# A change to a kernel

A Trainium2 kernel in Tile. Each change is traced through the code before it is run; then its result is given, and at the end why.

## The inputs

From the reference program:

~~~python
D_MODEL = 1024
BATCH = 1
SEQ = 2048
DEPTH = 1
CHUNK = 64
D_MIX = 2 * D_MODEL
SSD_WIDTH = D_MIX // 2
SSD_HEAD_DIM = 64
SSD_HEADS = SSD_WIDTH // SSD_HEAD_DIM
SSD_GROUPS = 2
SSD_STATE = 128
SSD_CONV = 4
SSD_XBC = SSD_WIDTH + 2 * SSD_GROUPS * SSD_STATE
ML_WIDTH = D_MIX - SSD_WIDTH
ML_HEADS = 8
ML_HEAD_DIM = ML_WIDTH // ML_HEADS
ML_CONV = 4
IN_COLS = (SSD_WIDTH + SSD_XBC + SSD_HEADS) + (4 * ML_WIDTH + 2 * ML_HEADS)
MOE_GROUPS = 4
EXPERTS_PER_GROUP = 8
N_EXPERTS = MOE_GROUPS * EXPERTS_PER_GROUP
TOP_K = 2
D_EXPERT = D_MODEL // 2
EPS = 1e-6
STAB_INIT = -1e30
kernel_name = "hybrid_ssd_mlstm_hiermoe_block"
_drawn_inputs = setup_inputs
def setup_inputs(seed: int = 0) -> dict:
    key = jax.random.key(seed)
    ks = jax.random.split(key, 26)
    nrm = lambda k, s, sc: jax.random.normal(k, s, jnp.float32) * sc
    dt0 = jnp.exp(jax.random.uniform(ks[6], (DEPTH, SSD_HEADS), jnp.float32, math.log(1e-3), math.log(1e-1)))
    return {
        "x": jax.random.normal(ks[0], (BATCH, SEQ, D_MODEL), jnp.float32),
        "norm1_w": 1.0 + nrm(ks[1], (DEPTH, D_MODEL), 0.02),
        "w_in": nrm(ks[2], (DEPTH, D_MODEL, IN_COLS), D_MODEL ** -0.5),
        "ssd_conv_w": nrm(ks[3], (DEPTH, SSD_CONV, SSD_XBC), SSD_CONV ** -0.5),
        "ssd_conv_b": nrm(ks[4], (DEPTH, SSD_XBC), 0.02),
        "ssd_dt_bias": dt0 + jnp.log(-jnp.expm1(-dt0)),
        "ssd_a_log": jnp.log(jax.random.uniform(ks[5], (DEPTH, SSD_HEADS), jnp.float32, 1.0, 16.0)),
        "ssd_d": 1.0 + nrm(ks[7], (DEPTH, SSD_HEADS), 0.1),
        "ssd_norm_w": 1.0 + nrm(ks[8], (DEPTH, SSD_WIDTH), 0.02),
        "ml_conv_w": nrm(ks[9], (DEPTH, ML_CONV, 2 * ML_WIDTH), ML_CONV ** -0.5),
        "ml_conv_b": nrm(ks[10], (DEPTH, 2 * ML_WIDTH), 0.02),
        "ml_i_bias": nrm(ks[11], (DEPTH, ML_HEADS), 0.1),
        "ml_f_bias": 3.0 + 3.0 * jax.random.uniform(ks[12], (DEPTH, ML_HEADS), jnp.float32),
        "ml_norm_w": 1.0 + nrm(ks[13], (DEPTH, ML_WIDTH), 0.02),
        "w_out": nrm(ks[14], (DEPTH, D_MIX, D_MODEL), D_MIX ** -0.5),
        "norm2_w": 1.0 + nrm(ks[15], (DEPTH, D_MODEL), 0.02),
        "router_g_w": nrm(ks[16], (DEPTH, D_MODEL, MOE_GROUPS), D_MODEL ** -0.5),
        "router_g_b": nrm(ks[17], (DEPTH, MOE_GROUPS), 0.01),
        "router_e_w": nrm(ks[18], (DEPTH, D_MODEL, N_EXPERTS), D_MODEL ** -0.5),
        "router_e_b": nrm(ks[19], (DEPTH, N_EXPERTS), 0.01),
        "exp_w_gate": nrm(ks[20], (DEPTH, N_EXPERTS, D_MODEL, D_EXPERT), D_MODEL ** -0.5),
        "exp_w_up": nrm(ks[21], (DEPTH, N_EXPERTS, D_MODEL, D_EXPERT), D_MODEL ** -0.5),
        "exp_w_down": nrm(ks[22], (DEPTH, N_EXPERTS, D_EXPERT, D_MODEL), D_EXPERT ** -0.5),
        "norm_f_w": 1.0 + nrm(ks[23], (D_MODEL,), 0.02),
    }
def setup_inputs(seed=0):
    import zlib
    import numpy as np
    out = dict(_drawn_inputs(seed))
    spreads = {}
    factors = {'ssd_norm_w': 10.332,
     'ml_conv_b': 4.011,
     'ml_i_bias': 64.0,
     'ml_norm_w': 16.059,
     'router_g_b': 28.155,
     'router_e_b': 19.045,
     'norm_f_w': 8.469,
     'norm2_w': 4.923}
    for name, (base, spread) in spreads.items():
        noise = np.random.default_rng([zlib.crc32(name.encode()), seed]).standard_normal(out[name].shape)
        drawn = base * np.exp(spread * noise) if base else spread * noise
        out[name] = __import__('jax').numpy.asarray(drawn.astype(out[name].dtype))
    for name, factor in factors.items():
        out[name] = (out[name] * factor).astype(out[name].dtype)
    return out
~~~

## The kernel

This version passes the check below. Parts that the changes do not touch are left out, as marked.

~~~python
from contextlib import ExitStack
from itertools import chain, islice
import concourse.bass as bass
import concourse.tile as tile
from concourse import mybir
from concourse._compat import with_exitstack
F32 = mybir.dt.float32
F32R = mybir.dt.float32r
I32 = mybir.dt.int32
U32 = mybir.dt.uint32
AF = mybir.ActivationFunctionType
OP = mybir.AluOpType
PSUM = bass.MemoryType.PSUM
DRAM = bass.MemoryType.DRAM
D = 1024
S = 2048
T = 512
NB = S // T
L = 128
NC = T // L
KD = D // 128
SH = 16
MH = 8
NE = 32
ASIDE = (4, 5, 6, 7, 24, 25, 26, 27)
NG = 4
FE = 512
EPS = 1e-6
NEG = -1e30
Z0, X0, B0, DT0, Q0, K0, V0, O0, I0 = 0, 1024, 2048, 2560, 2576, 3600, 4624, 5648, 6672
KSCALE = 128 ** -0.5
# ... lines 32 to 37 stand in the diff
def bc(ap, shape):
    return ap.to_broadcast(shape)
@with_exitstack
def hybrid_block_kernel(ctx, tc, x, norm1_w, w_in, ssd_conv_w, ssd_conv_b, ssd_dt_bias, ssd_a_log,
                        ssd_d, ssd_norm_w, ml_conv_w, ml_conv_b, ml_i_bias, ml_f_bias, ml_norm_w,
                        w_out, norm2_w, router_g_w, router_g_b, router_e_w, router_e_b,
                        exp_w_gate, exp_w_up, exp_w_down, norm_f_w, out, nblk=NB, dbg=None):
    nc = tc.nc
    V, A, G, PE = nc.vector, nc.scalar, nc.gpsimd, nc.tensor
    dbg = dbg or {}
    consts = ctx.enter_context(tc.tile_pool(name="consts", bufs=1))
    dram = ctx.enter_context(tc.tile_pool(name="dram", bufs=1, space=DRAM))
    x1d = dram.tile([S, D], F32, name="x1d")
    rx, mx = ExitStack(), ExitStack()
    rt = rx.enter_context(tc.tile_pool(name="rt", bufs=1, side="right"))
    ps_s = ctx.enter_context(tc.tile_pool(name="ps_s", bufs=2, space=PSUM))
    ps_y = ctx.enter_context(tc.tile_pool(name="ps_y", bufs=2, space=PSUM))
    pers = mx.enter_context(tc.tile_pool(name="pers", bufs=1))
    hp = mx.enter_context(tc.tile_pool(name="hp", bufs=2))
    ring = mx.enter_context(tc.tile_pool(name="ring", bufs=6))
    blk = mx.enter_context(tc.tile_pool(name="blk", bufs=1))
    gcol = mx.enter_context(tc.tile_pool(name="gcol", bufs=2))
    wp = mx.enter_context(tc.tile_pool(name="wp", bufs=2))
    tmp = mx.enter_context(tc.tile_pool(name="tmp", bufs=2))
    ps_acc = mx.enter_context(tc.tile_pool(name="ps_acc", bufs=4, space=PSUM))
    def sc(shape, name):
        return ps_s.tile(shape, F32, name=name, tag="sc")
    def x_load(b):
        xt = []
        for i in range(4):
            if i % 2 == 0:
                xi = ring.tile([128, 2, D], F32, name="xi", tag="ring")
            nc.sync.dma_start(xi[:, i % 2, :], x[b * T + i * 128:b * T + i * 128 + 128, :])
            xt.append(xi[:, i % 2, :])
        return xt
    x0 = x_load(0)
    it = tmp.tile([128, 128], I32, name="it", tag="ta")
# ... lines 75 to 90 stand in the diff
    eio = consts.tile([128, NE], F32, name="eio")
    G.iota(eio, pattern=[[1, NE]], base=0, channel_multiplier=0, allow_small_or_imprecise_dtypes=True)
    gio = consts.tile([128, NE], F32, name="gio")
    G.iota(gio, pattern=[[1, NG], [0, NE // NG]], base=0, channel_multiplier=0,
           allow_small_or_imprecise_dtypes=True)
    tio = consts.tile([128, S // 128], F32, name="tio")
    G.iota(tio, pattern=[[128, S // 128]], base=0, channel_multiplier=1, allow_small_or_imprecise_dtypes=True)
    lst = dram.tile([NE * S, 8], I32, name="lst")
    ohs = consts.tile([128, NE], F32, name="ohs")
# ... lines 100 to 110 stand in the diff
    CW_S, CW_M, CB_S, CB_M, N1, NS, NM, N2 = 0, 48, 112, 124, 140, 148, 156, 164
    if True:
        rows = tmp.tile([128, 2, 128], F32, name="rows", tag="th", bufs=3)
        V.memset(rows, 0.0)
        def prow(at, src, n):
            r, j = at % 124, at // 124
            G.dma_start(rows[r:r + n, j, :], src)
        prow(CW_S, ssd_conv_w.rearrange("k (t p) -> (k t) p", p=128), 48)
        prow(CW_M, ml_conv_w.rearrange("k (t p) -> (k t) p", p=128), 64)
        prow(CB_S, ssd_conv_b.rearrange("o (t p) -> (o t) p", p=128), 12)
        prow(CB_M, ml_conv_b.rearrange("o (t p) -> (o t) p", p=128), 16)
        prow(N1, norm1_w.rearrange("o (t p) -> (o t) p", p=128), 8)
        prow(NS, ssd_norm_w.rearrange("o (t p) -> (o t) p", p=128), 8)
        prow(NM, ml_norm_w.rearrange("o (t p) -> (o t) p", p=128), 8)
        prow(N2, norm2_w.rearrange("o (t p) -> (o t) p", p=128), 8)
        for j, w in ((0, 124), (1, 48)):
            pp = sc([128, 128], "pp")
            PE.transpose(pp[:, :w], rows[:w, j, :], ident[:w, :w])
            V.tensor_copy(pcol[:, j * 124:j * 124 + w], pp[:, :w])
        V.tensor_scalar(pcol[:, 0:N1], pcol[:, 0:N1], 0.5, None, op0=OP.mult)
        V.tensor_scalar(pcol[:, NM:NM + 8], pcol[:, NM:NM + 8], 0.5, None, op0=OP.mult)
        def brow(dst, src):
            nc.sync.dma_start(dst, src.to_broadcast([128, src.shape[1]]))
        brow(gb[:, 0:16], ssd_dt_bias)
        brow(gb[:, 16:24], ml_i_bias)
        brow(gb[:, 24:32], ml_f_bias)
        brow(dco, ssd_d)
        brow(coef[:, 0:16], ssd_a_log)
        A.activation(coef[:, 0:16], coef[:, 0:16], AF.Exp)
        V.memset(coef[:, 16:24], 1.0)
        V.tensor_scalar(coef, coef, -1.0, None, op0=OP.mult)
        wgr = tmp.tile([128, KD, 32], F32, name="wgr", tag="cacc")
        w3 = w_in.rearrange("(k p) c -> p k c", p=128)
        nc.sync.dma_start(wgr[:, :, 0:16], w3[:, :, DT0:DT0 + 16])
        nc.sync.dma_start(wgr[:, :, 16:32], w3[:, :, I0:I0 + 16])
        for k in range(KD):
            n1 = pcol[:, N1 + k:N1 + k + 1]
            A.activation(wg[:, k, 0:32], wgr[:, k, :], AF.Copy, scale=n1)
            V.scalar_tensor_tensor(wg[:, k, 32:64], wgr[:, k, :], n1, wg[:, k, 0:32].bitcast(F32), op0=OP.mult,
# ... lines 150 to 154 left out
        for k in range(KD):
# ... lines 156 to 158 left out
        V.tensor_scalar(s, v.bitcast(I32), 1, None, op0=OP.arith_shift_right)
# ... lines 160 to 172 left out
    def rsqrt(pool, o, v, n):
        for _ in rsqrt_steps(pool, o, v, n):
            pass
    hist = pers.tile([128, 28, 3], F32, name="hist")
    G.memset(hist, 0.0)
    st = pers.tile([128, 2, T], F32, name="st")
    G.memset(st, 0.0)
    cst = pers.tile([128, MH, 129], F32, name="cst")
    G.memset(cst, 0.0)
    mlast = pers.tile([8, 1], F32, name="mlast")
# ... lines 183 to 185 left out
    br1 = pers.tile([128, T], F32R, name="br1")
    V.tensor_copy(br1, zro)
    br2 = pers.tile([64, T], F32R, name="br2")
    V.tensor_copy(br2, zro[0:64])
    def split(hi, lo, src, w=None):
# ... lines 191 to 197 left out
    def wpieces(w, r0, nk, c0, scale=None):
        for kp in range(nk // 2):
            raw = wp.tile([128, 2, T], F32, name="raw", tag="raw")
            a = r0 + kp * 256
            loads.append(nc.sync.dma_start(raw, w[a:a + 256, c0:c0 + T].rearrange("(k p) c -> p k c", p=128)))
# ... lines 203 to 208 left out
    def accs():
        return [ps_acc.tile([128, T], F32, name="acc", tag="acc") for _ in range(4)]
    def product(kind, w, r0, nk, c0, src, scale=None, side=iter(())):
        acc = accs()
        ps = wpieces(w, r0, nk, c0, scale)
        for k0 in range(0, nk, 2):
            two = [next(ps), next(ps)]
            for i in range(4):
# ... lines 217 to 226 left out
                with tc.issue_after(mm.ins):
                    next(side, None)
# ... lines 229 to 249 left out
        V.scalar_tensor_tensor(dest, t, 1.0, a, op0=OP.add, op1=OP.mult)
    def spaced(steps, first, every=1):
        for _ in range(first):
            yield
        for _ in steps:
            for _ in range(every):
                yield
    def whole(steps):
        for _ in steps:
            pass
    def h_prep(xt, hs):
# ... lines 261 to 263 left out
        two = [[hp.tile([128, 4, T], F32R, name=n, tag=n) for n in ("hh", "hl")] for q in range(2)]
        hs += [[t[:, k % 4, :] for t in two[k // 4]] for k in range(KD)]
        for i in range(4):
            junk = tmp.tile([128, T], F32, name="junk", tag="th", bufs=3)
            for n in range(2):
                A.activation(junk, xt[i][:, n * T:n * T + T], AF.Square, accum_out=ssq[:, i, n:n + 1])
        V.tensor_tensor(sst, ssq[:, :, 0], ssq[:, :, 1], op=OP.add)
        V.tensor_scalar(sst, sst, 1.0 / D, EPS, op0=OP.mult, op1=OP.add)
# ... lines 272 to 285 left out
    def gates1(hs, to):
        gp = ps_y.tile([64, T], F32, name="gp", tag="py")
        for k in range(KD):
            for n in range(2):
                PE.matmul(gp, wg[:, k, :], hs[k][n], start=k + n == 0, stop=k + n == KD)
# ... lines 291 to 295 left out
        for c in range(NC):
            PE.matmul(gt[:, c, :], gs[:, c * L:c * L + L], selg, start=True, stop=True)
        yield
        gg = gcol.tile([128, NC, 32], F32, name="gg")
        V.tensor_tensor(gg, gt, bc(gb[:, None, :], [128, NC, 32]), op=OP.add)
# ... lines 301 to 305 left out
        A.activation(sy, sy, AF.Exp, scale=-1.0)
        sd = rt.tile([128, NC, 24], F32, name="sd")
        V.tensor_scalar(sd, sy, 2.0, None, op0=OP.add)
        V.reciprocal(sd, sd)
        V.tensor_tensor(sy, sy, sd, op=OP.mult)
        V.tensor_tensor(sd, sy, sy, op=OP.mult)
        sq = rt.tile([128, NC, 24], F32, name="sq")
        V.tensor_scalar(sq, sd, 1.0 / 17, None, op0=OP.mult)
        for d in (15, 13, 11, 9, 7, 5, 3):
            V.scalar_tensor_tensor(sq, sq, 1.0 / d, sd, op0=OP.add, op1=OP.mult)
        V.scalar_tensor_tensor(sq, sq, 1.0, sy, op0=OP.add, op1=OP.mult)
        V.tensor_scalar(sa, sa, 0.0, None, op0=OP.max)
        dt = gcol.tile([128, NC, 24], F32, name="dt")
        V.scalar_tensor_tensor(dt, sq, 2.0, sa, op0=OP.mult, op1=OP.add)
        ad = gcol.tile([128, NC, 24], F32, name="ad")
        V.tensor_tensor(ad, dt, bc(coef[:, None, :], [128, NC, 24]), op=OP.mult)
        to += [gg, dt, ad]
    def gates2(gg, dt, ad, to):
        cp = sc([128, 2, NC * 24], "cp")
        adf = ad.rearrange("p c h -> p (c h)")
        PE.matmul(cp[:, 0, :], tri, adf, start=True, stop=True)
# ... lines 327 to 331 left out
        eacs = gcol.tile([128, NC, SH], F32, name="eacs")
        A.activation(eacs, cum[:, :, 0:16], AF.Exp)
        etot = gcol.tile([128, NC, SH], F32, name="etot")
        A.activation(etot, tot[:, :, 0:16], AF.Exp)
        dec = gcol.tile([128, NC, SH], F32, name="dec")
# ... lines 337 to 373 left out
    def route_half(n, x1, r, alloc):
# ... lines 375 to 379 left out
        for i in range(5):
            if i < 4:
                junk = alloc([128, T], F32, name="junk", tag="th", bufs=3)
                A.activation(junk, x1[:, i, n * T:n * T + T], AF.Square, accum_out=r["s2"][:, i, n:n + 1])
# ... lines 384 to 397 left out
    def route(b, r):
        sq = rt.tile([128, 4], F32, name="rsq")
# ... lines 400 to 402 left out
        V.tensor_tensor(sq, r["s2"][:, :, 0], r["s2"][:, :, 1], op=OP.add)
        V.tensor_scalar(sq, sq, 1.0 / D, EPS, op0=OP.mult, op1=OP.add)
        rsqrt(rt, r2, sq, 4)
# ... lines 406 to 418 left out
        V.tensor_reduce(pg, ge, axis=mybir.AxisListType.X, op=OP.add)
        V.reciprocal(pg, pg)
        em = rt.tile([128, 4, NE], F32, name="em", tag="em")
        V.tensor_tensor(em, bc(gio[:, None, :], [128, 4, NE]), bc(gi[:, :, None], [128, 4, NE]), op=OP.is_equal)
# ... lines 423 to 434 left out
        V.tensor_scalar(sm, ex, 1.0, None, op0=OP.add)
# ... lines 436 to 438 left out
        oh = rt.tile([128, 2, 4, NE], F32, name="oh")
        for n in range(2):
            V.tensor_tensor(oh[:, n], bc(eio[:, None, :], [128, 4, NE]), bc(ei[:, :, n:n + 1], [128, 4, NE]),
                            op=OP.is_equal)
        ob = rt.tile([128, 4, NE], F32, name="ob", tag="em")
        V.tensor_tensor(ob, oh[:, 0], oh[:, 1], op=OP.add)
        pre = rt.tile([128, 5, NE], F32, name="pre")
# ... lines 446 to 448 left out
        pr = sc([128, 4, NE], "pr")
# ... lines 450 to 454 left out
        for n in range(2):
            V.tensor_tensor(oh[:, n], oh[:, n], pr, op=OP.mult)
            V.tensor_reduce(rk[:, :, n], oh[:, n], axis=mybir.AxisListType.X, op=OP.add)
        sl = rt.tile([128, 4, 2], I32, name="sl")
        V.scalar_tensor_tensor(sl, ei, float(S), rk, op0=OP.mult, op1=OP.add)
        tk = tio[:, 4 * b:4 * b + 4]
        key = rt.tile([128, 4, 2], F32, name="key")
        V.tensor_scalar(key, rk, 256.0, float(NE), op0=OP.is_ge, op1=OP.mult)
        V.tensor_tensor(key, key, ei, op=OP.add)
        en = rt.tile([128, 4, 2, 8], I32, name="ent")
        G.memset(en, 0)
        ef = en.bitcast(F32)
# ... lines 467 to 470 left out
        V.tensor_copy(en[:, :, :, 0], bc(tk[:, :, None], [128, 4, 2]))
        V.tensor_copy(ef[:, :, :, 2], gt)
        V.tensor_copy(ef[:, :, :, 3], bc(r2[:, :, None], [128, 4, 2]))
        if b == nblk - 1:
            pc = sc([1, NE], "pcnt")
            PE.matmul(pc, ones[:, 0:1], ohs, start=True, stop=True)
            V.tensor_scalar(cnt[:, 0:NE], pc, 63.0, None, op0=OP.add)
            V.tensor_scalar(cnt[:, NE:2 * NE], pc, 127.0, None, op0=OP.add)
            V.tensor_reduce(cnt[:, 2 * NE:], cnt[:, NE:2 * NE], axis=mybir.AxisListType.X, op=OP.max)
            V.tensor_scalar(cnt[:, 0:NE], cnt[:, 0:NE], 6, None, op0=OP.arith_shift_right)
            V.tensor_scalar(cnt[:, NE:], cnt[:, NE:], 7, None, op0=OP.arith_shift_right)
        return (last, lexp), en, sl
    def enlist(en, sl, i, n):
        d = G.indirect_dma_start(out=lst, out_offset=bass.IndirectOffsetOnAxis(ap=sl[:, i, n:n + 1], axis=0),
                                 in_=en[:, i, n, :], in_offset=None)
        for o in scat[1:]:
            tc.declare_no_dep(d.ins, o.ins, reason="other entries")
        after(d, scat[:1])
        scat.append(d)
# ... lines 490 to 502 left out
    def routed(b, x1, rs):
        yield from route_half(1, x1, rs, tmp.tile)
        _, en, sl = route(b, rs)
        todo.extend((en, sl, i, n) for i in range(4) for n in range(2))
# ... lines 507 to 511 left out
    def moe(x1, rs):
        me = ExitStack()
        wr_ = me.enter_context(tc.tile_pool(name="m_raw", bufs=RAW, reuse_waits="tile"))
        wk = me.enter_context(tc.tile_pool(name="m_w", bufs=WK, reuse_waits="tile"))
        pa = me.enter_context(tc.tile_pool(name="m_pa", bufs=4, space=PSUM, reuse_waits="tile"))
        seq = [i % NG * (NE // NG) + i // NG for i in range(NE)]
        def piece(raw, *subs):
            hi = wk.tile([128, 2, T], F32R, name="hi", tag="hi")
# ... lines 520 to 527 left out
        def load(w, e, r, c):
            raw = wr_.tile([128, 2, T], F32, name="mraw", tag="mraw")
            w = w[e] if isinstance(e, int) else w[bass.ds(e, 1)].rearrange("o r c -> (o r) c")
            loads.append(nc.sync.dma_start(raw, w[r:r + 256, c:c + T].rearrange("(k p) c -> p k c", p=128)))
            return raw
        def up_pieces(e):
            for kp in range(KD // 2):
                for w in (exp_w_gate, exp_w_up):
                    yield piece(load(w, e, kp * 256, 0), V)
        def down_pieces(e):
            for n in range(2):
                for fp in range(2):
                    yield piece(load(exp_w_down, e, fp * 256, n * T), V, G)
        def stream():
            yield from up_pieces(seq[0])
            for i, e in enumerate(seq):
                if i + 1 < NE:
                    yield from up_pieces(seq[i + 1])
                yield from down_pieces(e)
        ahead, rest = [], stream()
        def feed(n, side=iter(())):
            for _ in range(n):
                ahead.extend(islice(rest, 1))
                for _ in range(SIDE):
                    next(side, None)
        def pull(n):
            feed(n - len(ahead))
            w = ahead[:n]
            del ahead[:n]
            return w
        with tc.tile_pool(name="m_r", bufs=2, side="right", reuse_waits="tile") as mr:
            whole(route_half(1, x1, rs, mr.tile))
            whole(scaled(x1, mr.tile))
            whole(stores(x1d, S - T, x1))
            last, en, sl = route(nblk - 1, rs)
            for i in range(4):
                for n in range(2):
                    enlist(en, sl, i, n)
        with tc.issue_after(last[0].ins), tc.issue_after(last[1].ins):
            feed(FIRST)
        rx.close()
        mp = me.enter_context(tc.tile_pool(name="m_x", bufs=2, reuse_waits="tile"))
# ... lines 570 to 576 stand in the diff
            V.memset(t, 0.0)
        def gather(dst, src, en):
            return G.indirect_dma_start(out=dst, out_offset=None, in_=src,
                                        in_offset=bass.IndirectOffsetOnAxis(ap=en[:, 0:1], axis=0),
                                        bounds_check=S - 1, oob_is_err=False)
        def pair(n, name):
            return [mp.tile([128, n, 128], F32R, name=name + p) for p in "hl"]
        def turn(dst, src):
            hi, lo = dst
            for q in range(hi.shape[1] // 4):
                p = sc([128, 4, 128], "mt")
                for k in range(4):
                    PE.transpose(p[:, k, :], src[:, (4 * q + k) * 128:(4 * q + k) * 128 + 128], ident)
                split(hi[:, 4 * q:4 * q + 4, :], lo[:, 4 * q:4 * q + 4, :], p)
        def entry(at):
            en = mp.tile([128, 8], I32, name="en", bufs=10)
            after(nc.sync.dma_start(en, lst[at, :]), scat)
            return en
        def passes(p, x, k, w, first, last):
            for n, (a, ww) in enumerate(((x[0], w[0]), (x[1], w[0]), (x[0], w[1]))):
                PE.matmul(p, a[:, k, :], ww, start=first and n == 0, stop=last and n == 2)
        def up(t, x, w, k0):
            for i, ww in enumerate(w):
                k = k0 + i // 2
                passes(pas[t][i % 2], x, k, ww, k == 0, k == KD - 1)
        def both(p, x, k, w, first, last):
            one = [(p, x[0][:, k, :], w[0]), (p[0:64], x[0][:, k, 0:64], w[1])]
            for n, (o, a, ww) in enumerate(one[::-1] if last else one):
                PE.matmul(o, a, ww, start=first and n == 0, stop=last and n == 1)
        def up_half(x, w, k0):
            for i, ww in enumerate(w):
                k = k0 + i // 2
                both(pas[1][i % 2], x, k, ww, k == 0, k == KD - 1)
        def act_half(h, en):
            rs = en.bitcast(F32)[0:64, 3:4]
            u = mp.tile([64, T], F32, name="u", bufs=1)
            pg, pu = pas[1]
            A.copy(h[0:64], pg[64:128])
            A.activation(u, pu[64:128], AF.Copy, scale=rs)
            V.tensor_tensor(h[0:64], pg[0:64], h[0:64], op=OP.add)
            V.scalar_tensor_tensor(u, pu[0:64], rs, u, op0=OP.mult, op1=OP.add)
            A.activation(h[0:64], h[0:64], AF.Silu, scale=rs)
            G.tensor_tensor(h[0:64], u, h[0:64], op=OP.mult)
        def turn_half(dst, src, n):
            p = sc([128, n, 64], "mt")
# ... lines 622 to 628 stand in the diff
            for g in range(2):
                V.scalar_tensor_tensor(pv, pys[n][64 * g:64 * g + 64], en.bitcast(F32)[0:64, 2:3], pv,
                                       op0=OP.mult, op1=OP.add)
        def act(t, h, en):
# ... lines 633 to 667 stand in the diff
            u = pull(4)
            return [p[k] for i in range(0, 4, 2) for k in range(2) for p in u[i:i + 2]]
        def pull_down():
            return [p for u in pull(2) for p in u]
        def more(n, side=iter(())):
            feed(min(n, WK - len(ahead)), side)
        order = ExitStack()
        order.enter_context(tc.manual_schedule())
        ens, ns, xs, hs, ht = {}, {}, {}, {}, {}
        def entries(i):
            ens[i] = [entry(slice(seq[i] * S + t * 128, seq[i] * S + t * 128 + 128)) for t in range(2)]
            ns[i] = nc.values_load(cnt[0:1, seq[i]:seq[i] + 1], engines=ENGS, min_val=0, max_val=S // 64)
        def fetch(i):
            d = gather(xgs[0], x1d, ens[i][0])
            with tc.If(ns[i] > 2):
                gather(xgs[1], x1d, ens[i][1])
            return d
        feed(START - FIRST)
        entries(0)
# ... lines 687 to 693 stand in the diff
            with tc.If(ns[0] < 4) as c:
                turn_half(xs[0][1], xgs[1], KD)
            with c.Else():
                turn(xs[0][1], xgs[1])
        n = len(loads)
        more(WK)
        after(loads[n], [d])
        fetch(1)
# ... lines 702 to 798 stand in the diff
            for e in range(NE):
                nt = nc.values_load(cnt[0:1, NE + e:NE + e + 1], min_val=0, max_val=S // 128)
                with tc.If(nt > 2):
                    wu = list(up_pieces(e))
                    wu = [p[k] for i in range(0, KD, 2) for k in range(2) for p in wu[i:i + 2]]
                    wd = [p for u in down_pieces(e) for p in u]
                    with tc.For_i(2, nt, 1) as t:
                        en = entry(bass.ds(t * 128 + e * S, 128))
                        gather(xgs[0], x1d, en)
                        x, h, hp = pair(KD, "x"), mp.tile([128, T], F32, name="h"), pair(4, "h")
# ... lines 809 to 822 stand in the diff
    g1, gate, side, store = [], [], iter(()), iter(())
    whole(gates1(hs, g1))
    whole(gates2(*g1, gate))
    for b in range(nblk):
        t0 = b * T
        dt, cum, eacs, etot, dec, vs, enm = gate
        def hsrc(k, hs=hs):
            return hs[k]
        acc = product("c", w_in, 0, KD, B0, hsrc, N1, side)
        whole(side)
        bn, ct, cbm = [], [], []
        bt = []
        for j in range(4):
            g = j % 2
            if j < 2:
                t = tmp.tile([128, T], F32, name="bt", tag="m", bufs=3)
                bt.append(t)
            else:
                t = blk.tile([128, T], F32, name="ct%d" % g)
                ct.append(t)
            conv(acc[j], 8 + j, t)
        def bc_turn():
            for g in range(2):
                p = sc([128, NC, 128], "tb")
                for c in range(NC):
                    PE.transpose(p[:, c, :], bt[g][:, c * L:c * L + L], ident)
                t = blk.tile([128, NC, 128], F32, name="bn%d" % g)
                A.copy(t, p)
                bn.append(t)
                yield
                p = sc([128, NC, L], "cb")
                for c in range(NC):
                    s = slice(c * L, c * L + L)
                    PE.matmul(p[:, c, :], bt[g][:, s], ct[g][:, s], start=True, stop=True)
                t = blk.tile([128, NC, L], F32, name="cbm%d" % g)
                V.tensor_tensor(t, p, bc(tri[:, None, :], [128, NC, L]), op=OP.mult)
                cbm.append(t)
                yield
        def ssd_x(g, side=iter(())):
            acc = product("c", w_in, 0, KD, X0 + g * T, hsrc, N1, side)
            whole(side)
            xs = ring.tile([128, NC, T], F32, name="xs", tag="ring")
            for j in range(4):
# ... lines 866 to 870 left out
                A.copy(xs[:, :, j * 128:j * 128 + 128], p)
            return xs
# ... lines 873 to 876 left out
        def ssd_scan(g, xs):
            hg = slice(8 * g, 8 * g + 8)
            for half in range(2):
                py = [ps_y.tile([128, T], F32, name="py", tag="py") for _ in range(2)]
                xd = []
                for ci in range(2):
                    c = 2 * half + ci
                    t = tmp.tile([128, T], F32, name="xd", tag="ta")
                    G.tensor_tensor(v64(t), v64(xs[:, c, :]), h64(dt[:, c, hg]), op=OP.mult)
                    xd.append(t)
                for q in range(4):
                    ar = sc([128, 2, 2, L], "ar")
                    sg = tmp.tile([128, 2, 2, L], F32, name="sg", tag="sg")
                    for j in range(2):
                        h = 8 * g + 2 * q + j
                        PE.matmul(ar[:, j], bc(selA[:, h:h + 1], [128, 128]),
                                  br1[:, half * 256:half * 256 + 256], start=True, stop=True)
                        for ci in range(2):
                            c = 2 * half + ci
                            V.scalar_tensor_tensor(sg[:, j, ci], ar[:, j, ci], cum[:, c, h:h + 1], neg,
# ... lines 897 to 899 left out
                    V.tensor_tensor(m.rearrange("p j c l -> p j (c l)"), sg.rearrange("p j c l -> p j (c l)"),
                                    bc(cbm[g][:, 2 * half:2 * half + 2].rearrange("p c l -> p (c l)")[:, None, :],
# ... lines 902 to 906 left out
                for ci in range(2):
                    c = 2 * half + ci
# ... lines 909 to 919 left out
                    G.tensor_tensor(v64(xs[:, c, :]), v64(xs[:, c, :]), h64(dco[:, hg]), op=OP.mult)
                    G.tensor_tensor(xs[:, c, :], xs[:, c, :], y, op=OP.add)
# ... lines 922 to 934 left out
        x1 = rt.tile([128, 4, D], F32, name="x1")
        def out_quarter(u, mh, ml, halves=(0, 1), side=iter(())):
            for n in halves:
                acc = product("t", w_out, u * T, 4, n * T, lambda k: (mh[:, k], ml[:, k]), side=side)
# ... lines 939 to 941 left out
        def ssd_gate(g, xs):
            acc = product("t", w_in, 0, KD, Z0 + g * T, hsrc, N1)
            sy2 = gcol.tile([128, 4], F32, name="sy2")
            for i in range(4):
# ... lines 946 to 949 left out
                V.tensor_tensor(xs[:, i, :], xs[:, i, :], z, op=OP.mult)
                A.activation(t, xs[:, i, :], AF.Square, accum_out=sy2[:, i:i + 1])
# ... lines 952 to 954 left out
            for i in range(4):
                V.tensor_scalar(xs[:, i, :], xs[:, i, :], ry[:, i:i + 1], None, op0=OP.mult)
        def ssd_turn(g, xs, m):
            return transposed(lambda c, j: xs[:, c, j * 128:j * 128 + 128], NS + 4 * g, m)
        def ml_qk(c0, ct0, u, side=iter(())):
            dst = ring.tile([128, 4, T], F32, name="qk", tag="ring")
            acc = product("c", w_in, 0, KD, c0 + u * T, hsrc, N1, side)
            whole(side)
# ... lines 963 to 965 left out
        def ml_v(u):
            v = ring.tile([128, NC, 4, 129], F32, name="v", tag="ring")
            G.memset(v[:, :, :, 128:129], 1.0)
            acc = product("t", w_in, 0, KD, V0 + u * T, hsrc, N1)
# ... lines 970 to 972 left out
        def ml_scan(u, q, k, v):
            for j in range(4):
                hd = 4 * u + j
                ub = sc([128, NC, L], "ub")
                PE.matmul(ub, bc(selA[:, 16 + hd:17 + hd], [128, 128]), br1, start=True, stop=True)
                sg = tmp.tile([128, NC, L], F32, name="msg", tag="sg")
                for c in range(NC):
                    V.scalar_tensor_tensor(sg[:, c], ub[:, c], vs[:, c, hd:hd + 1], neg, op0=OP.add, op1=OP.min)
# ... lines 981 to 988 left out
                PE.matmul(ib, bc(selB[:, hd:hd + 1], [64, 128]), br2, start=True, stop=True)
# ... lines 990 to 1033 left out
        def ml_gate(u, v, side=iter(())):
            acc = product("t", w_in, 0, KD, O0 + u * T, hsrc, N1, side)
            whole(side)
# ... lines 1037 to 1043 left out
        if b == 0:
            pad = tmp.tile([128, 32, 8], I32, name="pad", tag="th", bufs=3)
            G.memset(pad, 0)
            G.memset(pad[:, :, 0:1], S)
            scat.append(G.dma_start(lst.rearrange("(p a b) w -> p a (b w)", p=128, b=32),
                        bc(pad.rearrange("p b w -> p (b w)")[:, None, :], [128, NE * S // 128 // 32, 256])))
        hs, g1, gate, m0, m1, rs = [], [], [], [], [], {}
# ... lines 1051 to 1068 left out
        more = b + 1 < nblk
        if more:
# ... lines 1071 to 1073 left out
        side = ml_out(1, v1, m1)
        if more:
            side = chain(h_prep(xt, hs), side, gates1(hs, g1))
        out_quarter(2, *m0, side=side)
        whole(side)
        side = iter(())
        if more:
            side = gates2(*g1, gate)
        out_quarter(3, *m1, halves=(0,), side=side)
        whole(side)
        side = route_half(0, x1, rs, tmp.tile)
        out_quarter(3, *m1, halves=(1,), side=side)
        whole(side)
        store = stores(out, t0, x1)
        if more:
            store = chain(store, scaled(x1, tmp.tile), stores(x1d, t0, x1))
        else:
            whole(store)
        if "x1" in dbg:
            nc.sync.dma_start(dbg["x1"][t0:t0 + T, :].rearrange("(i p) d -> p i d", p=128), x1)
        if more:
            side = routed(b, x1, rs)
# ... lines 1096 to 1101 left out
def kernel(**inputs):
# ... lines 1103 to 1107 left out
    for name in _INS:
# ... lines 1109 to 1112 left out
        args.append(nc.dram_tensor(f"in_{name}_dram", a.shape, mybir.dt.from_np(a.dtype), kind="ExternalInput").ap())
    args.append(nc.dram_tensor("out_0_dram", (S, D), F32, kind="ExternalOutput").ap())
# ... lines 1115 to 1117 left out
    return _np.asarray(r.results[0]["out_0_dram"]).reshape(1, S, D)
~~~

## The check

Each version is built for the chip and then run in the instruction-level simulator with its race detector on. The run must end, and the outputs must be finite and agree with the reference within bounds. A version can fail by a data race, a semaphore race, a deadlock, NaN or inf, wrong values, a read of memory that it has not written, or a refusal by the build. The simulator fills memory that was never written with NaN and refuses most reads of bytes that still belong to an earlier tile. Tile gives a tile its slot at its first write; tiles of one tag take their slots in the order in which the code first writes them, while other ready work may be reordered; a deadlock over slots is found when the kernel is built. The race detector takes semaphore waits and drains, with what follows from them, as order. Queue order serves between TensorE's matmuls and transposes, except in the row-tile case below; on another engine it does not order a compute instruction's write after an earlier compute instruction's read, whatever the distance. It also counts as data races, when nothing orders them, two engines on one PSUM bank and 32-partition quadrant, reads included; two matmuls from different row tiles of one tiling mode into one bank and quadrant; and two Pool instructions in which different Q7 cores both read or both write the same 16 partitions, the cores being counted from each operand's start partition. A wait on an engine's compute instruction covers its earlier compute instructions. Most reads of SBUF or PSUM bytes last written under another tensor's name are refused, padding included.

## Change 1, to the kernel above

~~~diff
--- before.py
+++ after.py
@@ -32,6 +32,7 @@
 RAW, WK = 6, 14
 ENGS = (mybir.EngineType.PE, mybir.EngineType.Activation, mybir.EngineType.DVE, mybir.EngineType.Pool)
 SIDE = 4
+ORDER = 'EABN3PQVHK3CXa2D1dY1eSF1g1T'
 FEED = 3, 1, 1, 1, 2, 4
 FIRST, START = 5, 10
 WB = 5
@@ -75,16 +76,16 @@
     G.iota(it, pattern=[[1, 128]], base=0, channel_multiplier=-1)
     ident = consts.tile([128, 128], F32, name="ident")
     V.tensor_scalar(ident, it, 0.0, None, op0=OP.is_equal)
-    tri = consts.tile([128, 128], F32, name="tri")
+    tri = pers.tile([128, 128], F32, name="tri")
     V.tensor_scalar(tri, it, 0.0, None, op0=OP.is_ge)
-    neg = consts.tile([128, 128], F32, name="neg")
+    neg = pers.tile([128, 128], F32, name="neg")
     V.tensor_scalar(neg, tri, 1.0, -NEG, op0=OP.subtract, op1=OP.mult)
     ones = consts.tile([128, 128], F32, name="ones")
     V.memset(ones, 1.0)
-    selA = consts.tile([128, 24], F32R, name="selA")
+    selA = pers.tile([128, 24], F32R, name="selA")
     V.tensor_tensor(selA[:, 0:16], ident[:, 0:16], ident[:, 32:48], op=OP.add)
     V.tensor_tensor(selA[:, 16:24], ident[:, 64:72], ident[:, 96:104], op=OP.add)
-    selB = consts.tile([64, 8], F32R, name="selB")
+    selB = pers.tile([64, 8], F32R, name="selB")
     V.tensor_tensor(selB, ident[0:64, 0:8], ident[0:64, 32:40], op=OP.add)
     tris = consts.tile([128, 128], F32, name="tris")
     V.tensor_scalar(tris, it, 0.0, None, op0=OP.is_gt)
@@ -100,11 +101,11 @@
     V.memset(ohs, 0.0)
     cnt = consts.tile([1, 2 * NE + 1], I32, name="cnt")
     pcol = consts.tile([128, 172], F32, name="pcol")
-    gb = consts.tile([128, 32], F32, name="gb")
-    coef = consts.tile([128, 24], F32, name="coef")
-    dco = consts.tile([128, SH], F32, name="dco")
-    wg = consts.tile([128, KD, 64], F32R, name="wg")
-    selg = consts.tile([64, 32], F32, name="selg")
+    gb = pers.tile([128, 32], F32, name="gb")
+    coef = pers.tile([128, 24], F32, name="coef")
+    dco = pers.tile([128, SH], F32, name="dco")
+    wg = pers.tile([128, KD, 64], F32R, name="wg")
+    selg = pers.tile([64, 32], F32, name="selg")
     V.tensor_tensor(selg, ident[0:64, 0:32], ident[0:64, 32:64], op=OP.add)
     wr = consts.tile([128, KD, 36], F32, name="wr")
     rb = consts.tile([128, 36], F32, name="rb")
@@ -570,7 +571,8 @@
         nf = mp.tile([128, D], F32, name="nf", bufs=1)
         nc.sync.dma_start(nf, norm_f_w.to_broadcast([128, D]))
         xgs = [mp.tile([128, D], F32, name="xg%d" % t, bufs=1) for t in range(2)]
-        pvs = [mp.tile([128, D], F32, name="pv%d" % t, bufs=1) for t in range(2)]
+        pvs = [[mp.tile([128, D], F32, name="pv%d" % t, tag="pv%d%d" % (t, q), bufs=1) for t in range(2)]
+               for q in range(2)]
         pas = [[pa.tile([128, T], F32, name="%s%d" % (n, t), bufs=1) for n in ("pg", "pu")] for t in range(2)]
         pys = [ps_y.tile([128, T], F32, name="pyd%d" % t, tag="py") for t in range(2)]
         for t in xgs:
@@ -622,7 +624,7 @@
             for k in range(n):
                 PE.transpose(p[:, k, :], src[0:64, k * 128:k * 128 + 128], ident[0:64, 0:64])
             split(dst[0][:, :, 0:64], dst[0][:, :, 64:128], p)
-        def down_half(h, w, n, en):
+        def down_half(pvs, h, w, n, en):
             for f, ww in enumerate(w):
                 both(pys[n], h, f, ww, f == 0, f == 3)
             pv = pvs[1][0:64, n * T:n * T + T]
@@ -633,35 +635,35 @@
             rs = en.bitcast(F32)[:, 3:4]
             A.activation(h, pas[t][0], AF.Silu, scale=rs)
             V.scalar_tensor_tensor(h, pas[t][1], rs, h, op0=OP.mult, op1=OP.mult)
-        def down(t, h, w, n, en):
+        def down(pvs, t, h, w, n, en):
             for f, ww in enumerate(w):
                 passes(pys[n], h, f, ww, f == 0, f == 3)
             pv = pvs[t][:, n * T:n * T + T]
             V.scalar_tensor_tensor(pv, pys[n], en.bitcast(F32)[:, 2:3], pv, op0=OP.mult, op1=OP.add)
-        def square(t, sq):
-            o = mp.tile([128, D], F32, name="junk", bufs=1)
+        def square(pvs, t, sq):
+            o = mp.tile([128, D], F32, name="o", bufs=2)
             A.activation(o, pvs[t], AF.Square, accum_out=sq[:, t:t + 1])
         def norm(r, sq):
             v = mp.tile([128, 2], F32, name="v")
             V.tensor_scalar(v, sq, 1.0 / D, EPS, op0=OP.mult, op1=OP.add)
             yield
             yield from rsqrt_steps(mp, r, v, 2)
-        def put(t, en, r):
+        def put(pvs, t, en, r):
             ef = en.bitcast(F32)
-            o = mp.tile([128, D], F32, name="o")
+            o = mp.tile([128, D], F32, name="o", bufs=2)
             A.activation(o, nf, AF.Identity, scale=ef[:, 4:5], bias=ef[:, 5:6])
             k = mp.tile([128, 1], F32, name="k")
             V.tensor_scalar(k, r[:, t:t + 1], ef[:, 4:5], ef[:, 5:6], op0=OP.mult, op1=OP.add)
-            V.scalar_tensor_tensor(o, pvs[t], k, o, op0=OP.mult, op1=OP.mult)
+            V.scalar_tensor_tensor(pvs[t], pvs[t], k, o, op0=OP.mult, op1=OP.mult)
             return G.indirect_dma_start(out=out, out_offset=bass.IndirectOffsetOnAxis(ap=en[:, 0:1], axis=0),
-                                        in_=o, in_offset=None, bounds_check=S - 1, oob_is_err=False)
+                                        in_=pvs[t], in_offset=None, bounds_check=S - 1, oob_is_err=False)
         puts = []
         def apart(i, d):
             for j, o in puts:
                 if i - j < NG:
                     tc.declare_no_dep(d.ins, o.ins, reason="rows of other groups")
         def puti(i, t, r):
-            d = put(t, ens[i][t], r)
+            d = put(pvs[i % 2], t, ens[i][t], r)
             apart(i, d)
             puts.append((i, d))
         def pull_up():
@@ -687,7 +689,7 @@
         entries(1)
         d = fetch(0)
         xs[0] = [pair(KD, "x") for t in range(2)]
-        for t in pvs:
+        for t in pvs[0] + pvs[1]:
             G.memset(t, 0.0)
         turn(xs[0][0], xgs[0])
         with tc.If(ns[0] > 2):
@@ -702,97 +704,102 @@
         sqs = [mp.tile([128, 2], F32, name="sq%d" % p, bufs=1) for p in range(2)]
         for t in sqs:
             V.memset(t, 1.0)
-        for i in range(NE + 1):
-            j, cur, nxt, late = i - 1, i < NE, i + 1 < NE, i > 0
-            if i + 2 < NE:
-                entries(i + 2)
-            if nxt:
+        def parts(i):
+            j, p = i - 1, (i - 1) % 2
+            late, cur = i > 0, i < NE
+            if i + 1 < NE:
                 xs[i + 1] = [pair(KD, "x") for t in range(2)]
-            if cur:
-                w = pull_up()
-                up(0, xs[i][0], w, 0)
-                with tc.If(ns[i] > 2):
-                    with tc.If(ns[i] < 4) as c:
-                        up_half(xs[i][1], w, 0)
+            w, wd, r = [], [], []
+            def whole_or_half(k, full, half):
+                with tc.If(ns[k] > 2):
+                    with tc.If(ns[k] < 4) as c:
+                        half()
                     with c.Else():
-                        up(1, xs[i][1], w, 0)
-            if late:
+                        full()
+            def upper(t, q):
+                if t == 0:
+                    w[:] = pull_up()
+                    up(0, xs[i][0], w, q)
+                else:
+                    whole_or_half(i, lambda: up(1, xs[i][1], w, q), lambda: up_half(xs[i][1], w, q))
+            def second():
+                def full():
+                    up(1, xs[i][1], w, KD // 2)
+                    act(1, hs[i][1], ens[i][1])
+                def half():
+                    up_half(xs[i][1], w, KD // 2)
+                    act_half(hs[i][1], ens[i][1])
+                whole_or_half(i, full, half)
+            def turn_h():
                 ht[j] = [pair(4, "h") for t in range(2)]
                 turn(ht[j][0], hs[j][0])
-                with tc.If(ns[j] > 2):
-                    with tc.If(ns[j] < 4) as c:
-                        turn_half(ht[j][1], hs[j][1], 4)
-                    with c.Else():
-                        turn(ht[j][1], hs[j][1])
-            if i > 1:
-                r = mp.tile([128, 2], F32, name="r")
-                side = norm(r, sqs[i % 2])
-                more(FEED[0], side)
-                whole(side)
-                puti(i - 2, 0, r)
-                with tc.If(ns[i - 2] > 2):
-                    puti(i - 2, 1, r)
-            else:
-                more(FEED[0])
-            if late:
-                apart(j, gather(pvs[0], out, ens[j][0]))
-                with tc.If(ns[j] > 2):
-                    apart(j, gather(pvs[1], out, ens[j][1]))
-            if cur:
-                w = pull_up()
-                up(0, xs[i][0], w, KD // 2)
-                if nxt:
-                    turn(xs[i + 1][0], xgs[0])
+            def act0():
                 hs[i] = [mp.tile([128, T], F32, name="h") for t in range(2)]
                 act(0, hs[i][0], ens[i][0])
-            more(FEED[1])
-            if cur:
+            def turn_x():
+                turn(xs[i + 1][0], xgs[0])
+            def downer(n):
+                wd.extend(pull_down())
+                down(pvs[p], 0, ht[j][0], wd[4 * n:], n, ens[j][0])
+            def down_second():
+                def full():
+                    for n in range(2):
+                        down(pvs[p], 1, ht[j][1], wd[4 * n:4 * n + 4], n, ens[j][1])
+                def half():
+                    for n in range(2):
+                        down_half(pvs[p], ht[j][1], wd[4 * n:4 * n + 4], n, ens[j][1])
+                whole_or_half(j, full, half)
+            def square1():
+                with tc.If(ns[j] > 2):
+                    square(pvs[p], 1, sqs[p])
+            def norms(k):
+                r.append(mp.tile([128, 2], F32, name="r"))
+                weave.append(norm(r[0], sqs[k % 2]))
+            def put1(k):
+                with tc.If(ns[k] > 2):
+                    puti(k, 1, r[0])
+            def rows():
+                apart(i, gather(pvs[i % 2][0], out, ens[i][0]))
                 with tc.If(ns[i] > 2):
-                    with tc.If(ns[i] < 4) as c:
-                        up_half(xs[i][1], w, KD // 2)
-                        act_half(hs[i][1], ens[i][1])
-                    with c.Else():
-                        up(1, xs[i][1], w, KD // 2)
-                        act(1, hs[i][1], ens[i][1])
-            more(FEED[2])
-            if late:
-                wd = pull_down()
-                down(0, ht[j][0], wd, 0, ens[j][0])
-            if nxt:
-                with tc.If(ns[i + 1] > 2):
-                    with tc.If(ns[i + 1] < 4) as c:
-                        turn_half(xs[i + 1][1], xgs[1], KD)
-                    with c.Else():
-                        turn(xs[i + 1][1], xgs[1])
-            more(FEED[3])
-            if late:
-                wd += pull_down()
-                down(0, ht[j][0], wd[4:], 1, ens[j][0])
-                square(0, sqs[j % 2])
-                if not cur:
-                    r = mp.tile([128, 2], F32, name="r")
-                    whole(norm(r, sqs[j % 2]))
-                    puti(j, 0, r)
-            if i + 2 < NE:
-                fetch(i + 2)
-            more(FEED[4])
-            if late:
-                with tc.If(ns[j] > 2):
-                    with tc.If(ns[j] < 4) as c:
-                        for n in range(2):
-                            down_half(ht[j][1], wd[4 * n:4 * n + 4], n, ens[j][1])
-                    with c.Else():
-                        for n in range(2):
-                            down(1, ht[j][1], wd[4 * n:4 * n + 4], n, ens[j][1])
-                    if not cur:
-                        square(1, sqs[j % 2])
-                        r = mp.tile([128, 2], F32, name="r")
-                        whole(norm(r, sqs[j % 2]))
-                        puti(j, 1, r)
-            more(FEED[5])
-            if late and cur:
-                with tc.If(ns[j] > 2):
-                    square(1, sqs[j % 2])
+                    apart(i, gather(pvs[i % 2][1], out, ens[i][1]))
+            return dict(
+                E=(i + 2 < NE, lambda: entries(i + 2)), F=(i + 2 < NE, lambda: fetch(i + 2)),
+                A=(cur, lambda: upper(0, 0)), B=(cur, lambda: upper(1, 0)), C=(cur, lambda: upper(0, KD // 2)),
+                D=(cur, second), a=(cur, act0), X=(i + 1 < NE, turn_x),
+                Y=(i + 1 < NE, lambda: whole_or_half(i + 1, lambda: turn(xs[i + 1][1], xgs[1]),
+                                                     lambda: turn_half(xs[i + 1][1], xgs[1], KD))),
+                H=(late, turn_h), K=(late, lambda: whole_or_half(j, lambda: turn(ht[j][1], hs[j][1]),
+                                                               lambda: turn_half(ht[j][1], hs[j][1], 4))),
+                d=(late, lambda: downer(0)), e=(late, lambda: downer(1)), g=(late, down_second),
+                S=(late, lambda: square(pvs[p], 0, sqs[p])), T=(late, square1),
+                N=(i > 1, lambda: norms(i)), P=(i > 1, lambda: puti(i - 2, 0, r[0])), Q=(i > 1, lambda: put1(i - 2)),
+                V=(cur, rows), n=(not cur, lambda: norms(j)), p=(not cur, lambda: puti(j, 0, r[0])),
+                q=(not cur, lambda: put1(j)))
+        weave, held = [], [0]
+        for i in range(NE + 1):
+            todo_ = parts(i)
+            for c in ORDER:
+                if c.isdigit():
+                    for _ in range(min(int(c), WK - len(ahead) - held[0])):
+                        feed(1)
+                        for _ in range(SIDE):
+                            if weave:
+                                next(weave[0], None)
+                else:
+                    if c in "PQpq":
+                        for x in weave:
+                            whole(x)
+                        weave.clear()
+                    ok, f = todo_[c]
+                    if ok:
+                        f()
+                        held[0] += {"A": 4, "C": 4, "d": 2, "e": 2, "B": -4, "D": -4, "g": -4}.get(c, 0)
+            if i == NE:
+                for c in "npq":
+                    if c == "p":
+                        for x in weave: whole(x)
+                        weave.clear()
+                    todo_[c][1]()
         order.close()
         nmax = nc.values_load(cnt[0:1, 2 * NE:2 * NE + 1], min_val=0, max_val=S // 128)
         with tc.If(nmax > 2):
@@ -809,14 +816,14 @@
                         turn(x, xgs[0])
                         up(0, x, wu, 0)
                         act(0, h, en)
-                        gather(pvs[0], out, en)
+                        gather(pvs[0][0], out, en)
                         turn(hp, h)
                         for n in range(2):
-                            down(0, hp, wd[4 * n:4 * n + 4], n, en)
+                            down(pvs[0], 0, hp, wd[4 * n:4 * n + 4], n, en)
                         r = mp.tile([128, 2], F32, name="r")
-                        square(0, sqs[0])
+                        square(pvs[0], 0, sqs[0])
                         whole(norm(r, sqs[0]))
-                        put(0, en, r)
+                        put(pvs[0], 0, en, r)
         me.close()
     hs = []
     whole(h_prep(x0, hs))
~~~

### Trace

1. Hunks in order.
- `ORDER`: a new string, 27 letters and digits.
- `tri`, `neg`, `selA`, `selB`, `gb`, `coef`, `dco`, `wg`, `selg` move from `consts` to `pers`.
- `pvs` becomes 2×2 tiles `[128, D]` fp32, tags pv00, pv10, pv01, pv11, `bufs=1`.
- `down_half`, `down` and `square` take `pvs`. The Square dump changes from tag "junk" to tag "o", `bufs=2`.
- `put` writes its product in place into `pvs[t]` and scatters from it. `puti` passes `pvs[i % 2]`.
- The memset covers all four pv tiles.
- The expert loop is rewritten as lettered parts. The gather from `out` moves from expert j to expert i. `held` caps the weight feed. The tail is n, p, q.
- The overflow loop uses `pvs[0]`.

2. Are the moved constants read after `pers` closes? After the setup code, the printed readers are `gates1`, `gates2`, `bc_turn`, `ssd_scan` and `ml_scan`, all mixer code. `route` and `moe` print `ident`, `ones`, `eio`, `gio`, `tio`, `ohs` and `cnt`, which stay in `consts`. Lines 446 to 448 and 450 to 454 of `route` are left out; `tris` stays in `consts`. No printed reader outlives the pool.

3. SBUF per partition in the expert phase. Added: two pv tiles, 2 × 4096 = 8192 B. Removed: "junk", 4096 B. Freed from `consts`: tri 512, neg 512, selA 96, selB 32, gb 128, coef 96, dco 64, wg 2048, selg 128, together 3616 B. Net growth is about 480 B before padding. In the mixer the bytes only change pool. The total cannot be formed from the printed lines.

4. pv parity. V at trip i gathers into `pvs[i % 2]`. At trip i+1, `p = (i - 1) % 2` evaluates to i % 2, so d, e, g, S and T use that pair. At trip i+2, P and Q call `puti(i - 2, ...)`, which takes `pvs[(i-2) % 2]`. Expert 4: gathered at trip 4 into `pvs[0]`, accumulated at trip 5, put at trip 6, and V of trip 6 refills `pvs[0]` after P and Q in "PQV". The scatter reads that tile and the gather writes it, a tile dependency that Tile waits on; `apart` is called only between the new DMA and entries of `puts`, see step 5. Rows skipped by `bounds_check` keep the memset zeros or earlier values, so all bytes are written.

5. Does `apart` drop a needed edge? `rows` calls `apart(i, gather(pvs[i % 2][0], out, ens[i][0]))`. `apart` runs `tc.declare_no_dep(d.ins, o.ins, ...)` for every `(j, o)` in `puts` with `i - j < NG`. At trip 2, P has just appended `(0, d)`, where d is the scatter with `in_=pvs[t]`, that is `pvs[0][0]`. Then V gathers into `pvs[0][0]`, and 2 − 0 = 2 < 4, so the pair is declared independent. This corrects step 4: the declaration names the two instructions, so it covers exactly the scatter that reads `pvs[0][0]` and the gather that overwrites it. Before the change the scatter read `o` and the gather wrote `pvs`, and the two shared only `out`, in rows of other groups.

6. Does anything else order them? The gather still depends on the last engine access, `V.scalar_tensor_tensor(pvs[t], pvs[t], k, o, ...)`, which comes before the scatter and says nothing of its completion. Both DMAs are issued from `G`. The Trainium skill, in "DMA: Bandwidth & Descriptors", states that nothing orders DMAs across the 16 engines and that only the completion semaphore gives an order. Between P and V stands only Q: `with tc.If(ns[k] > 2): puti(k, 1, r[0])`. Its scatter also passes through `apart` and is freed from P's. The block touches `pvs[0][1]`, `o`, `k`, `r`, `nf`, its entry tile and `out`, not `pvs[0][0]`. With ns ≤ 2 the body is skipped. No printed line waits on P's scatter. The same holds for Q's scatter against the second gather into `pvs[i % 2][1]`. The pattern repeats on trips 2 to 31: a write of SBUF with no order after a DMA read of the same 4096 B × 128 partitions.

7. DRAM ordering on `out`. The gather for expert i must see the put of expert i−4, which has the same group since `seq` cycles groups by `i % NG`. That put is issued at trip i−2, and i − j = 4 keeps the edge. Experts i−1 to i−3 are of other groups. The row logic holds.

8. The weight ring, tag "hi" with WK = 14. Before the loop `more(WK)` fills `ahead` to 14. Trip 0: A pulls 4 (ahead 10, held 4), B gives held 0; "3" gives 13; "3" is capped at 1, 14; C gives 10, held 4; "2" is capped at 0; D, "1" gives 11; then 12, 13, 14. Trip 1: A, B 10; 13; 14; C 10/4; D; 11; d 9/2; 10; e 8/4; 9; g held 0; 10. Trip 2: 6; 9; 12; C 8/4; "2" gives 10; D; 11; d 9/2; 10; e 8/4; 9; 10. The sum ahead + held never passes 14, and feeds total 3+3+2+1+1+1+1 = 12 against pulls 4+4+2+2 = 12. The pull order up0, up1, down0 matches `stream`. No slot cycle appears.

9. Other slots. "en" has `bufs=10`: at trip i, E adds i+2 while i−2 is still due for put, five experts × 2 = 10, as before. X of trip i runs after C and before D, as before. F follows X and Y, the readers of `xgs`. Tag "o" is written by ScalarE and read by VectorE only, so two slots suffice. H and K precede `act0`, which frees the `h` slots.

10. `norm` and the tail. N appends the generator, "3" steps it, P finishes it with `whole`. `sqs[i % 2]` was written at trip i−1 under p = (i−2) % 2. At trip 32, N appends `r[0]` from `sqs[0]`, correct for expert 30. Then n runs `norms(j)`, which appends `r[1]` from `sqs[1]`, but p and q pass `r[0]`. Expert 31 is therefore scaled with the norms of expert 30's rows. Where `ef[:, 4:5]` is nonzero, `k` is wrong: finite, wrong values. The lines that set fields 4 and 5 are left out. This arises only at the last trip.

11. Operands. The in-place `scalar_tensor_tensor` has SBUF inputs at partition 0 with full overlap, and the scatter source is SBUF. Nothing printed breaks a hardware rule. The overflow loop calls no `apart`, so its edges stay.

12. Weighing. Two faults were found. The dropped edge between the scatter from `pvs[0][0]` and the gather into it is met at trip 2, on every schedule, since the first tile's P and V stand outside any `If`. The wrong `r[0]` comes at trip 32 and shows only in the final comparison. Space grows by about half a KiB, a smaller risk. The forecast is a data race in SBUF on a pv tile, reported before the wrong values would be.

Verdict before the run: it fails with a data race (chance of passing: 6 in 100).

### Result

The version passed the check.

## Why change 1 passed

A near version deadlocked:

~~~text
DeadlockException: Deadlock detected!
Tile mraw_18860 (needed by I-18861, InstDMACopy from kernel.py::532) is waiting for a slot of tag 'mraw' (without tag= or offset=, a tile's tag is its name) of pool 'm_raw' (bufs=6); all of that tag's slots are held by mraw_18654, mraw_18661, mraw_18719, mraw_18752, mraw_18848, mraw_18854.
Tile hi_18656 (needed by I-18658, InstTensorCopy from kernel.py::522) is waiting for a slot of tag 'hi' (without tag= or offset=, a tile's tag is its name) of pool 'm_w' (bufs=14); all of that tag's slots are held by hi_18311, hi_18339, hi_18345, hi_18351, hi_18357, hi_18363, hi_18459, hi_18465, hi_18471, hi_18477, hi_18577, hi_18583, hi_18589, hi_18603.
[cut]
~~~

From that version to this one:

~~~diff
--- before.py
+++ after.py
@@ -708,4 +708,6 @@
             j, p = i - 1, (i - 1) % 2
             late, cur = i > 0, i < NE
+            if i + 1 < NE:
+                xs[i + 1] = [pair(KD, "x") for t in range(2)]
             w, wd, r = [], [], []
             def whole_or_half(k, full, half):
@@ -736,5 +738,4 @@
                 act(0, hs[i][0], ens[i][0])
             def turn_x():
-                xs[i + 1] = [pair(KD, "x") for t in range(2)]
                 turn(xs[i + 1][0], xgs[0])
             def downer(n):
@@ -775,10 +776,10 @@
                 V=(cur, rows), n=(not cur, lambda: norms(j)), p=(not cur, lambda: puti(j, 0, r[0])),
                 q=(not cur, lambda: put1(j)))
-        weave = []
+        weave, held = [], [0]
         for i in range(NE + 1):
             todo_ = parts(i)
             for c in ORDER:
                 if c.isdigit():
-                    for _ in range(min(int(c), WK - len(ahead))):
+                    for _ in range(min(int(c), WK - len(ahead) - held[0])):
                         feed(1)
                         for _ in range(SIDE):
@@ -793,6 +794,6 @@
                     if ok:
                         f()
+                        held[0] += {"A": 4, "C": 4, "d": 2, "e": 2, "B": -4, "D": -4, "g": -4}.get(c, 0)
             if i == NE:
-                todo_ = parts(i)
                 for c in "npq":
                     if c == "p":
~~~

The near run shows the weak place: the weight ring, tag "hi", 14 slots, under `tc.manual_schedule()`. Pieces pulled at A, C, d and e keep their slots until B, D and g. The passing cap counts them: `min(int(c), WK - len(ahead) - held[0])`. The rule comes from the code and the message: pieces fed ahead plus pieces pulled but not yet released must not pass 14.

The near version capped at `WK - len(ahead)`. By hand, trip 0 has 14 ahead, 10 after A, 13, 14, and 10 after C; "2" then asks for 12 + 4 = 16 slots before D. That fits `hi_18656` waiting on 14 held slots, with the six `mraw` slots likely stuck behind it. The trip is likely, not named. The old loop was protected there by `FEED`: 13, then 9, then 10 + 4 = 14.

The other risk is `apart` naming P's scatter from `pvs[i % 2][0]` and V's gather into it. The detector reported no race, so it found an order. A possible source is that both are issued from `G`, the reading one first: the skill's DMA page says that within one queue of one SDMA engine, when a later descriptor completes, an earlier one has finished reading; this was not run separately. The Trainium skill, "DMA: Bandwidth & Descriptors", names the completion semaphore as the order between DMAs; the simulator pass does not settle this on the chip.

The trace in hindsight. Steps 5 and 6 carried the forecast. Step 5 said the declaration "covers exactly the scatter that reads `pvs[0][0]` and the gather that overwrites it". Step 6 closed on "No printed line waits on P's scatter". Step 6 assumed that between two DMAs issued from `G` only the completion semaphore gives an order. That was not checked, so step 12's "on every schedule" was unsupported; the race was an open question. The run contradicts step 6's "no order after a DMA read": the detector found an order there.

Step 10 is false. It said n "appends `r[1]` from `sqs[1]`". The line is `weave.append(norm(r[0], sqs[k % 2]))`: `norms(j)` rewrites `r[0]` from `sqs[1]`, and `whole(x)` finishes it before p. The new tile stays unused, so the passing version does not have this fault. Neither of the "Two faults" of step 12 was met.

The counts of steps 3 and 8 recount correctly.

To carry over. When a loop is reordered around a prefetch ring under a manual schedule, count pieces fed ahead plus pieces pulled but still due for a later reader against `bufs` at each feed point. Before calling a stale tile or a dropped edge certain, read which tile the writer is actually given and, between two DMAs, whether one queue issues both with the reading one first.
